# A change to a kernel

A Trainium2 kernel in Tile. Each change is traced through the code before it is run; then its result is given, and at the end why.

## The inputs

From the reference program:

~~~python
D_MODEL = 2048
BATCH = 1
SEQ = 256
DEPTH = 2
HEAD_DIM = 128
ATTN_WIDTH = D_MODEL // 2
N_Q_HEADS = ATTN_WIDTH // HEAD_DIM
N_KV_HEADS = max(1, N_Q_HEADS // 4)
GQA_GROUP = N_Q_HEADS // N_KV_HEADS
KV_WIDTH = N_KV_HEADS * HEAD_DIM
WINDOW = 128
BLOCK = 128
GMLP_WIDTH = D_MODEL - ATTN_WIDTH
GMLP_HEAD_DIM = 128
N_GMLP_HEADS = GMLP_WIDTH // GMLP_HEAD_DIM
CHUNK = 128
IN_WIDTH = ATTN_WIDTH + 2 * KV_WIDTH + 2 * GMLP_WIDTH
D_FF = 5632
CONV_WIDTH = 3
ROPE_THETA = 10000.0
EPS = 1e-6
MASK_VALUE = -1e30
DEPTH_2 = 1
CTX_LEN = 256
GRID_W = 64
N_MOD = 6
D_MIX = D_MODEL
HY_W = D_MIX // 2
HY_GROUPS = 8
HY_ORDER = 2
HY_PROJ = (HY_ORDER + 1) * HY_W
HY_CONV = 3
HY_POS_EMB = 33
HY_FILT_H = 64
HY_TARGET = 1e-2
HY_FAST = 0.3
HY_SLOW = 1.5
SSD_W = D_MIX - HY_W
SSD_HEADDIM = 64
SSD_HEADS = SSD_W // SSD_HEADDIM
SSD_GROUPS = 2
SSD_HPG = SSD_HEADS // SSD_GROUPS
SSD_STATE = 128
SSD_CONV = 3
SSD_CHUNK = 128
SSD_XBC = SSD_W + 2 * SSD_GROUPS * SSD_STATE
def setup_inputs(seed=0):
    out = dict(first_inputs(seed))
    for name, value in second_inputs(seed + 1).items():
        if name != "x":
            out[name + "_2"] = value
    return out
def setup_inputs(seed=0):
    import zlib
    import numpy as np
    out = dict(_drawn_inputs(seed))
    spreads = {}
    factors = {'norm1_g': 3.058,
     'q_norm_g': 8.0,
     'k_norm_g': 8.0,
     'sink': 8.0,
     'sgu_ln_g': 8.0,
     'sgu_ln_b': 8.0,
     'b_s': 7.067,
     'attn_out_g': 5.664,
     'sgu_out_g': 5.943,
     'norm2_g': 5.311,
     'conv_b': 8.0,
     'ctx_2': 6.403,
     'c_ctx_2': 8.0,
     'norm1_w_2': 11.172,
     'hy_conv_b_2': 37.171,
     'filt_freq_2': 2.672,
     'hy_norm_w_2': 56.856,
     'ssd_conv_b_2': 64.0,
     'ssd_d_2': 64.0,
     'ssd_norm_w_2': 56.0,
     'norm2_w_2': 11.215}
    for name, (base, spread) in spreads.items():
        noise = np.random.default_rng([zlib.crc32(name.encode()), seed]).standard_normal(out[name].shape)
        drawn = base * np.exp(spread * noise) if base else spread * noise
        out[name] = jnp.asarray(drawn.astype(out[name].dtype))
    for name, factor in factors.items():
        out[name] = (out[name] * factor).astype(out[name].dtype)
    return out
~~~

## The kernel

This version passes the check below. Parts that the changes do not touch are left out, as marked.

~~~python
import math
from contextlib import ExitStack
import numpy as np
import concourse.bass as bass
import concourse.tile as tile
from concourse import mybir
F32 = mybir.dt.float32
F32R = mybir.dt.float32r
ALU = mybir.AluOpType
AF = mybir.ActivationFunctionType
AX = mybir.AxisListType
PSUM = bass.MemoryType.PSUM
P = 128
T = 256
D = 2048
KT = D // P
NH = 8
FF_T = 44
EPS = 1e-6
UNIT = 16
HALF = 8
MAGIC = 12582912.0
TWO_PI = (6.28125, 0.0019350051879882812, 3.0199159819e-07)
PI_LO = 3.1415925
RAW_BUFS = 3
HI_BUFS = 5
LO_BUFS = 4
HI_AHEAD = 4
LO_AHEAD = 3
MM_BUFS = 5
WO_FIRST = 8
LEAD_IN = (4, 2)
LEAD_O = 3
LEAD_UP = 2
LEAD_DOWN = 2
DOWN_MERGED = True
ADA_UP = 0.17
ADA_DOWN = 0.5
FFN_PIECES = [(0, 15), (15, 30), (30, 44)]
def tiles(w, ks, ms):
    K, M = w.shape
    v = w.reshape(K // P, P, M // P, P)
    return v[ks, :, ms, :]
def order_a(m_list, k_list):
    ks = [k for m in m_list for k in k_list]
    ms = [m for m in m_list for k in k_list]
    return ks, ms
def order_b(m_list, k_list):
    ks = [k for k in k_list for m in m_list]
    ms = [m for k in k_list for m in m_list]
    return ks, ms
def order_m(m_list, k_list, first):
    a, b = order_b(m_list[:first], k_list)
    c, d = order_a(m_list[first:], k_list)
    return a + c, b + d
# ... lines 56 to 84 left out
def units_of(a, ks, ms):
    t = tiles(a, np.array(ks), np.array(ms))
    return t.reshape(-1, UNIT, P, P).transpose(0, 2, 1, 3).reshape(-1, P, UNIT * P)
def cols(v):
    v = np.asarray(v, np.float32).reshape(-1, P)
    return v.T
PV = {}
def _pv(name, n):
    PV[name] = (PV["_n"], n)
    PV["_n"] += n
PV["_n"] = 0
for _l in range(2):
    for _n, _c in (
# ... lines 98 to 108 left out
def host(inp):
# ... lines 110 to 125 left out
    out["ctxT"] = np.ascontiguousarray(f["ctx_2"][0].T.reshape(KT, P, T).transpose(1, 0, 2))
    pv = np.zeros((P, PV["_n"]), np.float32)
    def put(name, v):
        o, n = PV[name]
        pv[:, o:o + n] = cols(v)
    for l in range(2):
        for n in ("norm1_g", "norm2_g", "attn_out_g", "sgu_out_g", "q_norm_g", "k_norm_g", "sgu_ln_g", "sgu_ln_b", "conv_b"):
# ... lines 133 to 148 left out
    put("ssd_d", np.repeat(f["ssd_d_2"][0], 64))
    out["pv"] = pv
    bc = lambda v: np.ascontiguousarray(np.broadcast_to(np.asarray(v, np.float32).reshape(1, -1), (P, v.size)))
    out["sink"] = bc(f["sink"].reshape(-1))
    out["bs"] = np.stack([bc(f["b_s"][l]) for l in range(2)])
    out["wsT"] = np.ascontiguousarray(f["w_s"].transpose(0, 3, 1, 2)).reshape(2, P, NH * P)
    out["cvec"] = np.stack([bc(f["c_2"][0]), bc(f["c_ctx_2"])])
    out["dtv"] = np.concatenate([bc(f["dt_bias_2"][0]), bc(f["a_log_2"][0])], axis=1)
# ... lines 157 to 166 left out
def constants():
# ... lines 168 to 173 left out
    s = np.sin(ang).T
    o["rope"] = np.concatenate([np.concatenate([c, c], 0), np.concatenate([s, -s], 0)], 1).astype(np.float32)
    i = np.arange(T)[:, None]
    j = np.arange(T)[None, :]
    m = np.where(np.abs(i - j) <= 128, 0.0, -1e30).astype(np.float32)
    o["mask"] = np.ascontiguousarray(m.reshape(2, P, T).transpose(1, 0, 2))
    o["ident"] = np.eye(P, dtype=np.float32)
    L = T
    w = 2 * np.pi * (np.arange(L) + 0.5) / (2 * L)
# ... lines 183 to 204 left out
def wait(n):
    for _ in range(n):
        yield
def late(n, g):
    yield from wait(n)
    yield from g
class Act:
    def __init__(self, t):
        self.t = t
        self.pend = set()
class Stream:
    def __init__(self, k, units):
        self.k = k
        self.units = units
        self.raw = {}
        self.his = {}
        self.dma_pos = 0
        self.hi_done = 0
        self.lo_done = 0
        self.cur = None
        self.cur_id = -1
        self.off = HALF
        self.halves = {}
        self.limit = 1 << 30
    def pump_dma(self, upto=1 << 30, after=None):
        nc = self.k.nc
        while self.dma_pos < min(self.units, self.lo_done // 2 + RAW_BUFS, upto):
            t = self.k.p_raw.tile([P, UNIT * P], F32, tag="raw", name="raw")
            w = self.k.i["wst"][self.dma_pos]
            if self.dma_pos == 0:
                h = HALF * P
                nc.sync.dma_start(out=t[:, :h], in_=w[:, :h])
                if after is not None:
                    after()
                nc.sync.dma_start(out=t[:, h:], in_=w[:, h:])
            else:
                nc.sync.dma_start(out=t, in_=w)
            self.raw[self.dma_pos] = t
            self.dma_pos += 1
    def emit_hi(self):
        u, half = divmod(self.hi_done, 2)
        if u >= self.units:
            return False
        self.pump_dma()
        sl = self.raw[u][:, half * HALF * P:(half + 1) * HALF * P]
        hi = self.k.p_hi.tile([P, HALF, P], F32R, tag="hi", name="hi")
        self.k.nc.scalar.copy(out=hi.rearrange("p a b -> p (a b)"), in_=sl)
        self.his[self.hi_done] = (hi, sl)
        self.hi_done += 1
        return True
    def emit_lo(self):
        if self.lo_done >= 2 * self.units:
            return False
        u, half = divmod(self.lo_done, 2)
        hi, sl = self.his.pop(self.lo_done)
        lo = self.k.p_lo.tile([P, HALF, P], F32R, tag="lo", name="lo")
# ... lines 261 to 266 left out
        if half == 1:
            self.raw.pop(u)
            self.pump_dma()
        return True
    def prefetch(self, cur):
        while self.hi_done < min(cur + HI_AHEAD, self.limit):
            if not self.emit_hi():
                break
        while self.lo_done < min(cur + LO_AHEAD, self.limit, self.hi_done):
            if not self.emit_lo():
                break
    def advance(self):
        self.halves.pop(self.cur_id, None)
        self.cur_id += 1
        self.prefetch(self.cur_id)
        self.cur = self.halves[self.cur_id]
        self.off = 0
    def tile(self, n=1):
        if self.off == HALF:
            self.advance()
        if self.off % 4 == 0:
            self.k.tick()
        o = self.off
        self.off += n
        hi, lo = self.cur
        return (
            hi[:, o:o + n].rearrange("p a b -> p (a b)"),
            lo[:, o:o + n].rearrange("p a b -> p (a b)"),
        )
class Prog:
    def __init__(self, tc, i, o, ctx):
        self.tc = tc
        self.nc = tc.nc
        self.i = i
        self.o = o
        self.ctx = ctx
        self.gens = []
        self.flags = set()
        self.rate = 0.0
    def pool(self, name, bufs=1, space=None, ctx=None):
        kw = {"space": space} if space is not None else {}
        return (ctx or self.ctx).enter_context(self.tc.tile_pool(name=name, bufs=bufs, **kw))
    def add(self, g):
        self.gens.append(g)
        return g
    def tick(self):
        for g in list(self.gens):
            try:
                next(g)
            except StopIteration:
                self.gens.remove(g)
    def drain(self, g=None):
        n = 0
        while self.gens if g is None else g in self.gens:
            self.tick()
            n += 1
            assert n < 10000
    def until(self, *names):
        while not all(n in self.flags for n in names):
            yield
    def need(self, act, k):
        n = 0
        while k in act.pend:
            self.tick()
            n += 1
            assert n < 10000, k
    def setup(self, units):
# ... lines 334 to 340 left out
        self.x = self.p_act.tile([P, KT, T], F32, name="x")
        self.u = [Act(self.p_act.tile([P, KT, 2, T], F32R, name=f"u{n}")) for n in range(2)]
        c = self.p_const
        self.pv = c.tile([P, PV["_n"]], F32, name="pv")
        self.ident = c.tile([P, P], F32, name="ident")
        self.ones = c.tile([P, P], F32, name="ones")
        self.eps = c.tile([P, 1], F32, name="eps")
        self.warm = c.tile([P, 1], F32, name="warm")
        self.acc = c.tile([P, T], F32, name="acc")
        self.vx = c.tile([P, T], F32, name="vx")
        self.rx = c.tile([P, T], F32, name="rx")
        self.vn = c.tile([P, 2], F32, name="vn")
        self.rn = c.tile([P, 2], F32, name="rn")
        self.mod = c.tile([P, 2, 96, 2], F32, name="mod")
        self.hdn = c.tile([64, T], F32, name="hdn")
        self.st = Stream(self, units)
    def col(self, name, j=0):
        o, n = PV[name]
        return self.pv[:, o + j:o + j + 1]
    def mmps(self):
        return self.p_mm.tile([P, 512], F32, tag="mm", name="mm")
    def aux(self):
        return self.p_aux.tile([P, 512], F32, tag="aux", name="aux")
    def mm3(self, d, hi, lo, act, k, first, last):
        nc = self.nc
        self.need(act, k)
        a = act.t[:, k]
        nc.tensor.matmul(d, lhsT=hi, rhs=a[:, 0], start=first, stop=False)
        nc.tensor.matmul(d, lhsT=hi, rhs=a[:, 1], start=False, stop=False)
        nc.tensor.matmul(d, lhsT=lo, rhs=a[:, 0], start=False, stop=last)
    def mm_a(self, ps, act, k, first, last, merged=False, dst=0):
        nc = self.nc
        hi, lo = self.st.tile()
        if merged:
            self.mm3(ps[:, dst * T:(dst + 1) * T], hi, lo, act, k, first, last)
            return
        self.need(act, k)
        a = act.t[:, k]
        nc.tensor.matmul(ps, lhsT=hi, rhs=a.rearrange("p a b -> p (a b)"), start=first, stop=False)
        nc.tensor.matmul(ps[:, T:2 * T], lhsT=lo, rhs=a[:, 0], start=False, stop=last)
    def mm_b(self, pss, act, k, n, first, last):
        nc = self.nc
        hi, lo = self.st.tile(n)
        self.need(act, k)
        for h in range(2):
            ps = pss[h][:, :n * P]
            ah = act.t[:, k, 0, h * P:(h + 1) * P]
            al = act.t[:, k, 1, h * P:(h + 1) * P]
            nc.tensor.matmul(ps, lhsT=ah, rhs=hi, start=first, stop=False)
            nc.tensor.matmul(ps, lhsT=ah, rhs=lo, start=False, stop=False)
            nc.tensor.matmul(ps, lhsT=al, rhs=hi, start=False, stop=last)
    def gemm_a(self, act, ks=range(KT), merged=False):
        return self.gemm_m(1, act, ks, merged)[0]
    def gemm_m(self, count, act, ks=range(KT), merged=False):
        pss = [self.mmps() for _ in range(count)]
        ks = list(ks)
        for n, k in enumerate(ks):
            for ps in pss:
                self.mm_a(ps, act, k, n == 0, n == len(ks) - 1, merged)
        return pss
    def put_hi(self, act, k, src, scale=None):
        nc = self.nc
        d = act.t[:, k, 0]
        if scale is None:
            nc.scalar.copy(out=d, in_=src)
        else:
            nc.scalar.activation(out=d, in_=src, func=AF.Copy, scale=scale)
    def put_lo(self, act, k, src, scale=None):
        nc = self.nc
        d = act.t[:, k]
        if scale is None:
            nc.vector.tensor_tensor(out=d[:, 1], in0=src, in1=d[:, 0].bitcast(F32), op=ALU.subtract)
        else:
            nc.vector.scalar_tensor_tensor(
                out=d[:, 1], in0=src, scalar=scale, in1=d[:, 0].bitcast(F32), op0=ALU.mult, op1=ALU.subtract
            )
        act.pend.discard(k)
    def sq(self, pool, src, first, acc):
        if first:
            self.nc.scalar.activation(out=acc, in_=src, func=AF.Square)
            return None
        s = pool.tile([P, T], F32, tag="sq", name="sq", bufs=2)
        self.nc.scalar.activation(out=s, in_=src, func=AF.Square)
        return s
    def sq_add(self, s, acc):
        if s is not None:
            self.nc.vector.tensor_tensor(out=acc, in0=acc, in1=s, op=ALU.add)
    def norm(self, name, r, acc, n, v=None, nat=None):
        nc = self.nc
        self.flags.discard(name)
        ps = self.aux()
        nc.tensor.matmul(ps[:, :T], lhsT=self.ones, rhs=acc, start=True, stop=True)
        w = T
        if nat is not None:
            for h in range(2):
                nc.tensor.matmul(
                    ps[:, T + h:T + h + 1], lhsT=acc[:, h * P:(h + 1) * P], rhs=self.ones[:, 0:1], start=True, stop=True
                )
        yield
        nc.scalar.activation(out=r, in_=ps[:, :T], func=AF.Sqrt, scale=1.0 / n, bias=self.eps)
        if nat is not None:
            rn, vn = nat
            nc.scalar.activation(out=rn, in_=ps[:, T:T + 2], func=AF.Sqrt, scale=1.0 / n, bias=self.eps)
            nc.vector.tensor_scalar(
                out=vn, in0=ps[:, T:T + 2], scalar1=1.0 / n, scalar2=EPS, op0=ALU.mult, op1=ALU.add
            )
        if v is not None:
            nc.vector.tensor_scalar(out=v, in0=ps[:, :T], scalar1=1.0 / n, scalar2=EPS, op0=ALU.mult, op1=ALU.add)
        yield
        nc.vector.reciprocal(out=r, in_=r)
        if nat is not None:
            nc.vector.reciprocal(out=rn, in_=rn)
        self.flags.add(name)
    def warm_sqrt(self):
        self.nc.scalar.activation(out=self.warm, in_=self.eps, func=AF.Sqrt)
    def load_x(self):
        nc = self.nc
        nc.gpsimd.memset(self.ones, 1.0)
        nc.gpsimd.memset(self.eps, EPS)
        o, n = PV["norm1_g0"]
        assert o == 0
        nc.scalar.dma_start(out=self.pv[:, 0:n], in_=self.i["pv"][:, 0:n])
        xq = lambda q: nc.sync.dma_start(out=self.x[:, 2 * q:2 * q + 2], in_=self.i["xT"][:, 2 * q:2 * q + 2])
        xq(0)
        self.st.pump_dma(1, after=lambda: xq(1))
        xq(2)
        self.st.pump_dma(2)
        for q in (3, 4, 5):
            xq(q)
        self.st.pump_dma(3)
        for q in (6, 7):
            xq(q)
        nc.sync.dma_start(out=self.pv[:, n:], in_=self.i["pv"][:, n:])
        nc.sync.dma_start(out=self.ident, in_=self.i["ident"])
        self.u[0].pend = set(range(KT))
        self.st.limit = 2
        self.add(self.first_norm())
    def first_norm(self):
        nc = self.nc
        for k in range(KT):
            xk = self.x[:, k]
            g = self.col("norm1_g0", k)
            self.put_hi(self.u[0], k, xk, scale=g)
            self.put_lo(self.u[0], k, xk, scale=g)
            self.st.limit += 1
            if k % 2 == 0:
                yield
        self.st.limit = 1 << 30
        for k in range(KT):
            xk = self.x[:, k]
            if k == 0:
                nc.scalar.activation(out=self.acc, in_=xk, func=AF.Square)
            else:
                s = (self.vx, self.rx)[k % 2]
                nc.scalar.activation(out=s, in_=xk, func=AF.Square)
                yield
                nc.vector.tensor_tensor(out=self.acc, in0=self.acc, in1=s, op=ALU.add)
                yield
        yield from wait(2)
        yield from self.norm("nx", self.rx, self.acc, D, v=self.vx, nat=(self.rn, self.vn))
    def mixer(self, l, ps0):
        nc = self.nc
        u0, u1 = self.u
        with ExitStack() as ctx:
            p = self.pool(f"mix{l}", ctx=ctx)
            rope = p.tile([P, 512], F32, name="rope")
            mask = p.tile([P, 2, T], F32, name="mask")
            sink = p.tile([P, NH], F32, name="sink")
            qb = p.tile([P, NH, P], F32, name="qb")
            wsT = p.tile([P, NH, P], F32, name="wsT")
            nc.sync.dma_start(out=rope, in_=self.i["rope"])
            nc.sync.dma_start(out=mask, in_=self.i["mask"])
            nc.sync.dma_start(out=sink, in_=self.i["sink"][:, l * NH:(l + 1) * NH])
            nc.sync.dma_start(out=qb, in_=self.i["bs"][l].rearrange("p (h q) -> p h q", h=NH))
            nc.sync.dma_start(out=wsT, in_=self.i["wsT"][l].rearrange("p (h q) -> p h q", h=NH))
            kg = p.tile([P, 512], F32, tag="pt", name="kg", bufs=1)
            qrot = p.tile([P, NH, T], F32, name="qrot")
            kn = p.tile([P, 2, T], F32, name="kn")
            v = p.tile([P, 2, T], F32, name="v")
            gv = p.tile([P, 2, NH * P], F32, name="gv")
            qs = p.tile([P, 2, NH], F32, name="qs")
            acca = p.tile([P, T], F32, name="acca")
            accs = p.tile([P, T], F32, name="accs")
            fl = lambda n: f"{n}.{l}"
            def tmp(tag, bufs=2):
                return p.tile([P, T], F32, tag=tag, name=tag, bufs=bufs)
            def qk(ps, h, is_q):
                c1 = tmp("c1")
                s = tmp("s", 3)
                nc.scalar.copy(out=c1, in_=ps[:, T:])
                yield
                nc.vector.tensor_tensor(out=s, in0=ps[:, :T], in1=c1, op=ALU.add)
                yield from wait(2)
                cg = rope if is_q else kg
                if is_q and h >= 6:
                    yield from self.until(fl(f"k{h - 6}"))
                sq = tmp("sq")
                nc.scalar.activation(out=sq, in_=s, func=AF.Square)
                dst = qrot[:, h]
                t2 = tmp("t2")
                nc.vector.tensor_tensor(out=dst, in0=s, in1=cg[:, :T], op=ALU.mult)
                nc.vector.tensor_tensor(out=t2[0:64], in0=s[64:128], in1=cg[64:128, T:], op=ALU.mult)
                nc.vector.tensor_tensor(out=t2[64:128], in0=s[0:64], in1=cg[0:64, T:], op=ALU.mult)
                nc.vector.tensor_tensor(out=dst, in0=dst, in1=t2, op=ALU.add)
                yield from wait(2)
                a = self.aux()
                if is_q:
                    for b in range(2):
                        nc.tensor.matmul(
                            a[:, b:b + 1], lhsT=sq[:, b * P:(b + 1) * P], rhs=self.ones[:, 0:1], start=True, stop=True
                        )
                    yield
                    nc.vector.tensor_copy(out=qs[:, :, h], in_=a[:, 0:2])
                    self.flags.add(fl(f"q{h}"))
                    return
                nc.tensor.matmul(a[:, :T], lhsT=self.ones, rhs=sq, start=True, stop=True)
                yield
                w = kn[:, h - 6]
                nc.vector.tensor_scalar(out=w, in0=a[:, :T], scalar1=1.0 / P, scalar2=None, op0=ALU.mult)
                yield from self.until("nx")
                nc.vector.scalar_tensor_tensor(out=w, in0=self.vx, scalar=EPS, in1=w, op0=ALU.mult, op1=ALU.add)
                yield from wait(2)
# ... lines 563 to 565 left out
                nc.vector.tensor_tensor(out=w, in0=qrot[:, h], in1=w, op=ALU.mult)
                self.flags.add(fl(f"k{h - 6}"))
            def v_ev(pss):
                for b in range(2):
                    nc.scalar.activation(out=v[:, b], in_=pss[b][:, :T], func=AF.Copy, scale=self.rn[:, b:b + 1])
                self.flags.add(fl("v"))
                return
                yield
            def quad(g, b):
                s = p.tile([P, 4, T], F32, tag="s4", name="s4", bufs=1)
                for h2 in range(2):
# ... lines 577 to 583 left out
                    for hh in (2 * h2, 2 * h2 + 1):
                        h = 4 * g + hh
                        nc.vector.scalar_tensor_tensor(
                            out=s[:, hh], in0=a[:, (hh % 2) * T:(hh % 2 + 1) * T], scalar=qs[:, b, h:h + 1],
                            in1=mask[:, b], op0=ALU.mult, op1=ALU.add,
                        )
                mx = p.tile([P, 4], F32, tag="mx", name="mx", bufs=2)
                es = p.tile([P, 4], F32, tag="es", name="es", bufs=2)
                den = p.tile([P, 4], F32, tag="den", name="den", bufs=2)
                yield
                nc.vector.tensor_reduce(out=mx, in_=s, axis=AX.X, op=ALU.max)
                nc.vector.tensor_tensor(out=mx, in0=mx, in1=sink[:, 4 * g:4 * g + 4], op=ALU.max)
                nc.vector.tensor_tensor(out=es, in0=sink[:, 4 * g:4 * g + 4], in1=mx, op=ALU.subtract)
                nc.vector.tensor_scalar(out=mx, in0=mx, scalar1=-1.0, scalar2=None, op0=ALU.mult)
                yield from wait(2)
# ... lines 599 to 611 left out
                pt = p.tile([P, 2, 4, P], F32, tag="pt", name="pt", bufs=1)
                for kb in range(2):
                    a = self.aux()
                    for hh in range(4):
                        nc.tensor.transpose(a[:, hh * P:(hh + 1) * P], s[:, hh, kb * P:(kb + 1) * P], self.ident)
                    yield
                    nc.scalar.copy(out=pt[:, kb].rearrange("p a b -> p (a b)"), in_=a)
                self.flags.add(fl(f"t{g}{b}"))
                yield from wait(2)
                a = self.aux()
# ... lines 622 to 629 left out
                q4 = p.tile([P, 4, P], F32, tag="pt", name="q4", bufs=1)
# ... lines 631 to 638 left out
                for hh in range(4):
# ... lines 640 to 649 left out
                    if b == 1:
                        u1.pend.discard(h)
                self.flags.add(fl(f"o{g}{b}"))
            def attention():
                yield from self.until(*[fl(f"q{h}") for h in range(8)], fl("k0"), fl("k1"), fl("v"))
                e = p.tile([P, 2], F32, name="qe")
                nc.vector.tensor_scalar(out=e, in0=self.vn, scalar1=EPS, scalar2=None, op0=ALU.mult)
# ... lines 657 to 663 left out
                for g in range(2):
                    for b in range(2):
                        self.add(quad(g, b))
                        yield from self.until(fl(f"t{g}{b}"))
                yield from self.until(fl("o11"))
                yield from wait(2)
                yield from self.norm(fl("ra"), acca, acca, NH * P)
            def gate_bias():
                for j in range(2):
                    a = self.aux()
                    nc.tensor.matmul(
                        a, lhsT=self.ones, rhs=wsT[:, 4 * j:4 * j + 4].rearrange("p a b -> p (a b)"), start=True, stop=True
                    )
                    yield
                    for hh in range(4):
                        h = 4 * j + hh
                        nc.vector.scalar_tensor_tensor(
                            out=qb[:, h], in0=a[:, hh * P:(hh + 1) * P], scalar=self.col(f"sgu_ln_b{l}", h), in1=qb[:, h],
                            op0=ALU.mult, op1=ALU.add,
                        )
                    yield
            def gv_ev(pss, n):
# ... lines 686 to 694 left out
                rr = p.tile([P, 2], F32, name="rr")
                mvs = []
                for b in range(2):
                    st = p.tile([P, 2, 6], F32, tag="bn", name="bn", bufs=2)
                    mv = p.tile([P, 2], F32, tag="mv", name="mv", bufs=2)
                    for m in range(2):
                        nc.vector.bn_stats(out=st[:, m], in_=gv[:, b, m * 512:(m + 1) * 512])
                    nc.vector.bn_aggr(out=mv, in_=st)
                    mvs.append(mv)
                yield from wait(2)
# ... lines 705 to 708 left out
                for b in range(2):
# ... lines 710 to 712 left out
                    )
                self.flags.add(fl("ln"))
            def gu_ev(ps, h):
                c1 = tmp("c1")
# ... lines 717 to 722 left out
                nc.scalar.activation(out=s, in_=s, func=AF.Gelu_apprx_tanh)
                while fl("ln") not in self.flags:
                    yield
                    if fl("ln") in self.flags:
                        yield from wait(2)
                a = self.aux()
                for c in range(2):
                    nc.tensor.matmul(
                        a[:, c * P:(c + 1) * P], lhsT=gv[:, c, h * P:(h + 1) * P], rhs=wsT[:, h], start=True, stop=True
                    )
                yield
                t = p.tile([P, 2, P], F32, tag="t2", name="t2", bufs=2)
                for c in range(2):
                    nc.vector.scalar_tensor_tensor(
                        out=t[:, c], in0=a[:, c * P:(c + 1) * P], scalar=self.col(f"sgu_ln_g{l}", h), in1=qb[:, h],
                        op0=ALU.mult, op1=ALU.add,
                    )
                nc.vector.tensor_tensor(out=s, in0=s, in1=t.rearrange("p a b -> p (a b)"), op=ALU.mult)
                yield from wait(2)
                gcol = self.col(f"sgu_out_g{l}", h)
                self.put_hi(u1, 8 + h, s, scale=gcol)
                q = self.sq(p, s, h == 0, accs)
                yield
                self.put_lo(u1, 8 + h, s, scale=gcol)
                self.sq_add(q, accs)
                if h == NH - 1:
                    yield from wait(2)
                    yield from self.norm(fl("rs"), accs, accs, NH * P)
            u1.pend = set(range(KT))
            def rope_gains():
                yield from wait(8 if l == 0 else 0)
                nc.vector.tensor_scalar(out=kg, in0=rope, scalar1=self.col(f"k_norm_g{l}"), scalar2=None, op0=ALU.mult)
                nc.vector.tensor_scalar(out=rope, in0=rope, scalar1=self.col(f"q_norm_g{l}"), scalar2=None, op0=ALU.mult)
            self.add(rope_gains())
            if l == 0:
                ps0 = self.gemm_m(LEAD_IN[0], u0)
            else:
                self.add(self.norm("nx", self.rx, self.acc, D, v=self.vx, nat=(self.rn, self.vn)))
            for j in range(10):
                n = 2 * j if ps0 else 0
                ps = ps0.pop(0) if ps0 else self.gemm_a(u0)
                if j < 2:
                    self.add(late(n, qk(ps, 6 + j, False)))
                else:
                    self.add(late(n, qk(ps, j - 2, True)))
            pss = [self.mmps(), self.mmps()]
            for k in range(KT):
                self.mm_b(pss, u0, k, 2, k == 0, k == KT - 1)
            self.add(v_ev(pss))
            self.add(gate_bias())
            self.add(attention())
            for n in range(2):
                pss = [self.mmps(), self.mmps()]
                for k in range(KT):
                    self.mm_b(pss, u0, k, 4, k == 0, k == KT - 1)
# ... lines 778 to 781 left out
            def wo_ev(ps, m):
                yield from self.until(fl("ra"), fl("rs"))
                xm = self.x[:, m]
                for d, r in ((0, acca), (1, accs)):
# ... lines 786 to 794 left out
                self.sq_add(q, self.acc)
            self.flags.discard("nx")
            m = 0
            while m < 16:
# ... lines 799 to 811 left out
    def ffn(self, l, next_gain, ps0):
        nc = self.nc
        u0, u1 = self.u
        with ExitStack() as ctx:
            p = self.pool(f"ffn{l}", ctx=ctx)
            self.add(self.ada(p, l))
            def up_ev(ps, c, res, j):
                h = p.tile([P, T], F32, tag="h", name="h", bufs=3)
                a = p.tile([P, T], F32, tag="a", name="a", bufs=4)
                yield from self.until("nx")
                nc.vector.tensor_tensor(out=h, in0=ps[:, :T], in1=self.rx, op=ALU.mult)
                yield from wait(2)
# ... lines 824 to 836 left out
                if len(res) == 1:
                    yield from wait(2)
                    nc.scalar.activation(out=a, in_=a, func=AF.Silu)
                    self.flags.add((l, c))
                    return
                yield from self.until((l, c - FF_T))
                g = res[0]
                nc.vector.tensor_tensor(out=g, in0=g, in1=a, op=ALU.mult)
# ... lines 845 to 848 left out
            def down_ev(ps, m, last):
                xm = self.x[:, m]
                nc.vector.tensor_tensor(out=xm, in0=xm, in1=ps[:, :T], op=ALU.add)
                if not DOWN_MERGED:
                    nc.vector.tensor_tensor(out=xm, in0=xm, in1=ps[:, T:], op=ALU.add)
                if not last:
                    return
                yield from wait(2)
                if next_gain is not None:
                    self.put_hi(u0, m, xm, scale=self.col(next_gain, m))
                q = self.sq(p, xm, m == 0, self.acc)
                yield
                if next_gain is not None:
                    self.put_lo(u0, m, xm, scale=self.col(next_gain, m))
                self.sq_add(q, self.acc)
            for pi, (j0, j1) in enumerate(FFN_PIECES):
# ... lines 865 to 872 left out
                for j in range(j0, j1):
                    res = []
                    for c in (j, FF_T + j):
                        ps = ps0.pop(0) if ps0 else self.gemm_a(u0, merged=True)
                        if not res:
                            u1.pend.add(j - j0)
                        self.add(up_ev(ps, c, res, j - j0))
# ... lines 880 to 883 left out
                while m < 16:
                    for ps in self.gemm_m(LEAD_DOWN if m == 0 else 1, u1, range(j1 - j0), merged=DOWN_MERGED):
                        if last and m == 0 and next_gain is not None:
                            u0.pend = set(range(KT))
                        self.add(down_ev(ps, m, last))
                        m += 1
            self.warm_sqrt()
            self.flags.discard("nx")
            pss = self.gemm_m(LEAD_IN[1], u0) if l == 0 else None
            self.drain()
            return pss
    def ada(self, p, l):
# ... lines 896 to 898 left out
        sc = p.tile([P, na, D], F32, name="sc")
        nc.sync.dma_start(out=sc, in_=self.i["cvec"][0:na].rearrange("a p d -> p a d"))
        ring = {}
        nxt = 0
        def load():
            nonlocal nxt
            if nxt < len(js):
                t = p.tile([P, D], F32, tag="ad", name="ad", bufs=2)
                nc.sync.dma_start(out=t, in_=self.i["ada"][js[nxt]])
                ring[js[nxt]] = t
                nxt += 1
# ... lines 910 to 920 left out
        for j in js:
            raw = ring.pop(j)
            for hf in range(2):
                for a in range(na):
# ... lines 925 to 928 left out
                    junk = p.tile([P, D // 2], F32, tag="junk", name="junk", bufs=1)
# ... lines 930 to 936 left out
    def modulation(self, a, chunk, dst):
        nc = self.nc
        o, _ = PV["b_ada"]
        m = self.mod[:, a, 16 * chunk:16 * chunk + 16]
        nc.vector.tensor_tensor(out=dst, in0=m[:, :, 0], in1=m[:, :, 1], op=ALU.add)
        nc.vector.tensor_tensor(
            out=dst, in0=dst, in1=self.pv[:, o + 16 * chunk:o + 16 * chunk + 16], op=ALU.add,
        )
    def gain(self, a, chunk, wname, dst):
        o, _ = PV[wname]
        self.modulation(a, chunk, dst)
        self.nc.vector.scalar_tensor_tensor(
            out=dst, in0=dst, scalar=1.0, in1=self.pv[:, o:o + 16], op0=ALU.add, op1=ALU.mult
        )
    def ctx_stats(self, p):
        nc = self.nc
        self.accc = p.tile([P, T], F32, name="accc")
        self.gc = p.tile([P, KT], F32, name="gc")
        self.shc = p.tile([P, KT], F32, name="shc")
        for q in range(4):
            cx = p.tile([P, 4, T], F32, tag="cx", name="cx", bufs=2)
            nc.sync.dma_start(out=cx, in_=self.i["ctxT"][:, 4 * q:4 * q + 4])
            for _ in range(8):
                yield
# ... lines 961 to 967 left out
    def ctx_norm(self, p):
        nc = self.nc
        u0 = self.u[0]
        yield from self.until("nc")
        self.gain(1, 1, "norm1_w", self.gc)
        self.modulation(1, 0, self.shc)
        for q in range(4):
            cx = p.tile([P, 4, T], F32, tag="cx", name="cx", bufs=2)
            nc.sync.dma_start(out=cx, in_=self.i["ctxT"][:, 4 * q:4 * q + 4])
            for _ in range(4):
                yield
            for k in range(4):
                t = p.tile([P, T], F32, tag="ct", name="ct", bufs=2)
# ... lines 981 to 989 left out
    def filter_mlp(self, p):
        nc = self.nc
        fw = p.tile([64, 131], F32, name="fw")
        ft = p.tile([33, T], F32, name="ft")
        nc.sync.dma_start(out=fw, in_=self.i["fw12"])
        nc.sync.dma_start(out=ft, in_=self.i["feats"])
        yield from wait(16)
        src = ft
        for n in range(2):
# ... lines 999 to 1002 left out
            y = p.tile([64, T], F32, tag="fy", name="fy", bufs=2)
            kk = p.tile([64, T], F32, tag="fk", name="fk", bufs=1)
# ... lines 1005 to 1022 left out
    def conv(self, ps, c, pre, a, rows):
        nc = self.nc
        w = T // rows
        av = a.rearrange("p (r w) -> p r w", r=rows)
        pv = ps.rearrange("p (r w) -> p r w", r=rows)
        nc.scalar.activation(
            out=a, in_=ps, func=AF.Identity, scale=self.col(f"{pre}_w1", c), bias=self.col(f"{pre}_b", c)
        )
        yield
        nc.vector.scalar_tensor_tensor(
            out=av[:, :, 1:w], in0=pv[:, :, 0:w - 1], scalar=self.col(f"{pre}_w0", c), in1=av[:, :, 1:w],
            op0=ALU.mult, op1=ALU.add,
        )
        nc.vector.scalar_tensor_tensor(
            out=av[:, :, 0:w - 1], in0=pv[:, :, 1:w], scalar=self.col(f"{pre}_w2", c), in1=av[:, :, 0:w - 1],
            op0=ALU.mult, op1=ALU.add,
        )
    def norm_all(self, p, act, g, sh, burst, per):
# ... lines 1041 to 1045 left out
        for k in range(KT + 2):
            if k < KT:
                t = p.tile([P, T], F32, tag="t2", name="t2", bufs=4)
# ... lines 1049 to 1062 left out
    def block2(self):
        with ExitStack() as ctx:
            p = self.pool("b2", ctx=ctx)
            g1 = p.tile([P, KT], F32, name="g1")
            with ExitStack() as ctx2:
                pp = self.pool("ssd", ctx=ctx2)
                held = self.ssd(pp, g1)
            with ExitStack() as ctx2:
                pp = self.pool("hy", ctx=ctx2)
                self.hyena(pp, g1, held)
    def ssd(self, pp, g1):
        nc = self.nc
        u0, u1 = self.u
        st_ = self.st
        xs = pp.tile([P, 8, T], F32, name="xs")
        cT = pp.tile([P, 2, T], F32, name="cT")
        bT = pp.tile([P, 2, T], F32, name="bT")
        st = pp.tile([P, 2, 2, 512], F32, name="st")
        dtl = pp.tile([P, 2, 32], F32, name="dtl")
        acs = pp.tile([P, 2, 32], F32, name="acs")
        acT = pp.tile([32, T], F32, name="acT")
        tri = pp.tile([P, 2, 2, T + 1], F32, name="tri")
        with ExitStack() as ctx3:
            pc = self.pool("ctx", ctx=ctx3)
            gl = pc.tile([P, KT], F32, name="gl")
            shl = pc.tile([P, KT], F32, name="shl")
            self.gain(0, 1, "norm1_w", gl)
            self.modulation(0, 0, shl)
            self.modulation(0, 2, g1)
            st_.limit = st_.cur_id + 1 + 4
            st_.prefetch(st_.cur_id + 1)
            self.add(self.norm_all(pc, u1, gl, shl, 3, 2))
            self.tick()
            wd = pc.tile([P, KT, 32], F32, tag="xw", name="wd", bufs=1)
            dtv = pc.tile([P, 64], F32, name="dtv")
# ... lines 1098 to 1100 left out
            wdh = pc.tile([P, KT, 32], F32R, name="wdh")
            wdl = pc.tile([P, KT, 32], F32R, name="wdl")
            bcn = pc.tile([P, 2, 2, P], F32, name="bcn")
            xcn = pc.tile([P, 2, 8 * P], F32, name="xcn")
            dt4 = pc.tile([P, 4, 32], F32, name="dt4")
            dta = pc.tile([P, 4, 32], F32, name="dta")
            wct = pc.tile([P, 2, 32], F32, name="wct")
            def lat_ev(ps, m):
                if m < 8:
                    dst = xs[:, m]
                elif m < 10:
                    dst = bT[:, m - 8]
                else:
                    dst = cT[:, m - 10]
                yield from self.conv(ps[:, :T], m, "ssd", dst, 4)
                yield
                nc.scalar.activation(out=dst, in_=dst, func=AF.Silu)
                self.flags.add(f"lat{m}")
            def ctx_ev(ps, m):
                a = pc.tile([P, T], F32, tag="ca", name="ca", bufs=2)
# ... lines 1121 to 1125 left out
                for b in range(2):
                    nc.tensor.transpose(q[:, b * P:(b + 1) * P], a[:, b * P:(b + 1) * P], self.ident)
                yield
                dst = xcn[:, :, m * P:(m + 1) * P] if m < 8 else bcn[:, :, m - 8]
                nc.scalar.copy(out=dst, in_=q[:, :T].rearrange("p (a b) -> p a b", a=2))
                self.flags.add(f"ctx{m}")
            def dt_gen():
                for _ in range(4):
# ... lines 1134 to 1150 left out
                sp = lambda nm: pc.tile([P, 4, 32], F32, tag=nm, name=nm, bufs=1)
# ... lines 1152 to 1183 left out
                def cums(base, off, strict):
                    for lt in range(2):
                        for d in range(2):
                            js = [j for j in range(2) if j == lt or (j < lt) == ((d == 0) != strict)]
                            m = 1 - d if strict else d
                            o = 1 - d
                            for n, j in enumerate(js):
                                nc.tensor.matmul(
                                    a[:, base + lt * 32 + d * 16:base + lt * 32 + d * 16 + 16],
                                    lhsT=tri[:, m, j, lt * P + o:lt * P + o + P],
                                    rhs=dta[:, off + j, d * 16:d * 16 + 16], start=n == 0, stop=n == len(js) - 1,
                                )
# ... lines 1196 to 1203 left out
                for lt in range(2):
                    nc.tensor.transpose(b[:32, lt * P:(lt + 1) * P], acs[:, lt], self.ident)
                yield
                nc.vector.tensor_copy(out=acT, in_=b[:32, :T])
                self.flags.add("dt")
            def states():
                yield from self.until("dt", *[f"ctx{m}" for m in range(10)])
                for d in range(2):
                    pss = [self.mmps(), self.mmps()]
                    for s in range(2):
                        xw = pc.tile([P, 16, 64], F32, tag="xw", name="xw", bufs=1)
# ... lines 1215 to 1225 left out
                    for g in range(2):
                        nc.scalar.copy(out=st[:, d, g], in_=pss[g])
            views = []
            for m in (8, 9):
                ps = self.mmps()
                for k in range(KT):
                    hi, lo = st_.tile()
# ... lines 1233 to 1243 left out
            views = None
            st_.limit = 1 << 30
            self.add(dt_gen())
            for m in range(8):
                pl = self.mmps()
                for k in range(KT):
                    hi, lo = st_.tile()
# ... lines 1251 to 1260 left out
        with ExitStack() as ctx3:
            pc = self.pool("lat", ctx=ctx3)
            xn = pc.tile([P, 2, 8 * P], F32, name="xn")
            gm = pc.tile([P, 2, 2, 384], F32, name="gm")
            accg = [self.vx, self.rx]
            def prep():
                def trans(s, q):
                    a = self.aux()
                    for j in range(4):
                        nc.tensor.transpose(a[:, j * P:(j + 1) * P], xs[:, 4 * q + j, s * P:(s + 1) * P], self.ident)
                    yield
                    nc.scalar.copy(out=xn[:, s, q * 512:(q + 1) * 512], in_=a)
                for g in range(2):
# ... lines 1274 to 1285 left out
                    for s in range(2):
                        yield from trans(s, g)
                    self.flags.add(f"prep{g}")
            def pair(j):
                g = j // 4
# ... lines 1291 to 1293 left out
                sel = pc.tile([32, 2, P], F32, tag="sel", name="sel", bufs=1)
# ... lines 1295 to 1300 left out
                def bc(hh):
                    h = 2 * j + hh
                    a = self.aux()
                    for d in range(2):
                        r = d * 16 + h
                        nc.tensor.matmul(
                            a[:, d * T:(d + 1) * T], lhsT=self.ident[:32, r:r + 1].to_broadcast([32, P]), rhs=acT,
                            start=True, stop=True,
                        )
                    return a
                def diff(hh, a):
                    h = 2 * j + hh
                    e = pc.tile([P, 2, 384], F32, tag="e", name="e", bufs=2)
                    for d, s, l0, l1, off in parts:
                        nc.vector.tensor_scalar(
                            out=e[:, d, off:off + l1 - l0], in0=a[:, d * T + l0:d * T + l1],
                            scalar1=acs[:, s, d * 16 + h:d * 16 + h + 1], scalar2=0.0, op0=ALU.subtract, op1=ALU.min,
                        )
                    return e
                def weigh(hh, e):
                    h = 2 * j + hh
                    for d, s, l0, l1, off in parts:
                        nc.vector.scalar_tensor_tensor(
                            out=e[:, d, off:off + l1 - l0], in0=e[:, d, off:off + l1 - l0],
                            scalar=dtl[:, s, d * 16 + h:d * 16 + h + 1], in1=gm[:, g, d, off:off + l1 - l0],
                            op0=ALU.mult, op1=ALU.mult,
                        )
                def mix(hh, e):
                    h = 2 * j + hh
                    for n, (d, s, l0, l1, off) in enumerate((parts[0], parts[3], parts[1], parts[2])):
                        nc.tensor.matmul(
                            py[hh * 64:(hh + 1) * 64, l0:l1], lhsT=xn[:, s, h * 64:(h + 1) * 64],
                            rhs=e[:, d, off:off + l1 - l0], start=n == 0, stop=n == 3,
                        )
# ... lines 1335 to 1354 left out
                ef = pc.tile([P, 512], F32, tag="ef", name="ef", bufs=1)
# ... lines 1356 to 1368 left out
            def zg_ev(ps, j):
                g = j // 4
                z = pc.tile([P, T], F32, tag="z", name="z", bufs=2)
# ... lines 1372 to 1404 left out
    def hyena(self, pp, g1, held):
        nc = self.nc
        u0, u1 = self.u
        dft = pp.tile([P, 2, 512], F32, name="dft")
        idft = pp.tile([P, 4, T], F32, name="idft")
        nc.scalar.dma_start(out=dft, in_=self.i["dft"])
        nc.scalar.dma_start(out=idft, in_=self.i["idft"])
        def filt(c, res):
            f3 = pp.tile([64, 512], F32, tag="f3", name="f3", bufs=1)
            wn = pp.tile([P, 2, 2 * P], F32, tag="wn", name="wn", bufs=1)
# ... lines 1415 to 1417 left out
            hw = pp.tile([P, 2, 2, 2, P], F32, tag="hw", name="hw", bufs=1)
            pm = pp.tile([P, 2, 2, 2, P], F32, tag="pm", name="pm", bufs=1)
            kf = pp.tile([P, 2, 2, 2, P], F32, tag="kf", name="kf", bufs=3)
            rn = pp.tile([P, 2], F32, tag="rn", name="rn", bufs=3)
# ... lines 1422 to 1458 left out
        def convs(ps, c, i, res):
            a = pp.tile([P, T], F32, tag="hc", name="hc", bufs=7)
            res.append(a)
            yield from self.conv(ps[:, :T], i * 8 + c, "hy", a, 4)
            self.flags.add(f"hc{c}.{i}")
        def hy(c, fres, cres):
# ... lines 1465 to 1468 left out
            for o in range(2):
# ... lines 1470 to 1472 left out
                zb = pp.tile([P, T], F32, tag="zb", name="zb", bufs=2)
                nc.scalar.activation(out=zb, in_=z, func=AF.Copy, scale=self.col(f"hy_bias{o}", c))
                yield
                zn = pp.tile([P, 2, P], F32, tag="zn", name="zn", bufs=2)
# ... lines 1477 to 1485 left out
                ta = pp.tile([P, 2, 2, P], F32, tag="ta", name="ta", bufs=1)
                tb = pp.tile([P, 2, 2, P], F32, tag="tb", name="tb", bufs=1)
# ... lines 1488 to 1491 left out
                y = pp.tile([P, 4, P], F32, tag="y", name="y", bufs=1)
# ... lines 1493 to 1507 left out
            sq = pp.tile([P, T], F32, tag="hq", name="hq", bufs=1)
# ... lines 1509 to 1538 left out
        def wout_ev(ps, m):
            xm = self.x[:, m]
            nc.vector.scalar_tensor_tensor(
                out=xm, in0=ps, scalar=g1[:, m:m + 1], in1=xm, op0=ALU.mult, op1=ALU.add
            )
            yield
            s = self.sq(pp, xm, m == 0, self.acc)
            yield
            self.sq_add(s, self.acc)
# ... lines 1548 to 1550 left out
        for m in range(nf):
            for k in range(8, 16):
                hi, lo = self.st.tile()
                self.mm3(pss[m], hi, lo, u0, k, k == 8 and m % 2 == 0, False)
        for m in range(nf):
            for k in range(8):
                hi, lo = self.st.tile()
# ... lines 1558 to 1567 left out
    def mlp(self):
        nc = self.nc
        u0, u1 = self.u
        with ExitStack() as ctx:
            p = self.pool("mlp", ctx=ctx)
            g2 = p.tile([P, KT], F32, name="g2")
            gl = p.tile([P, KT], F32, name="gl2")
            shl = p.tile([P, KT], F32, name="shl2")
# ... lines 1576 to 1580 left out
            def up_ev(ps, j):
                c1 = p.tile([P, T], F32, tag="c1", name="c1", bufs=2)
                s = p.tile([P, T], F32, tag="s", name="s", bufs=4)
                nc.scalar.copy(out=c1, in_=ps[:, T:])
                yield
                nc.vector.tensor_tensor(out=s, in0=ps[:, :T], in1=c1, op=ALU.add)
                nc.vector.scalar_tensor_tensor(out=s, in0=s, scalar=0.0, in1=s, op0=ALU.max, op1=ALU.mult)
                yield from wait(2)
                self.put_hi(u0, j, s)
                yield
                self.put_lo(u0, j, s)
            def down_ev(ps, m, last):
                xm = self.x[:, m]
                for h in range(2):
                    nc.vector.scalar_tensor_tensor(
                        out=xm, in0=ps[:, h * T:(h + 1) * T], scalar=g2[:, m:m + 1], in1=xm, op0=ALU.mult, op1=ALU.add
                    )
                if last:
                    yield from wait(2 if m < 15 else 0)
                    s = self.sq(p, xm, m == 0, self.acc)
                    yield
                    self.sq_add(s, self.acc)
# ... lines 1603 to 1641 left out
def kernel(**inputs):
# ... lines 1643 to 1646 left out
    i = {
        n: nc.dram_tensor(f"in_{n}", a.shape, mybir.dt.from_np(a.dtype), kind="ExternalInput").ap()
        for n, a in arrays.items()
    }
    o = {"out": nc.dram_tensor("out", (P, KT, T), F32, kind="ExternalOutput").ap()}
# ... lines 1652 to 1657 left out
~~~

## The check

Each version is built for the chip and then run in the instruction-level simulator with its race detector on. The run must end, and the outputs must be finite and agree with the reference within bounds. A version can fail by a data race, a semaphore race, a deadlock, NaN or inf, wrong values, a read of memory that it has not written, or a refusal by the build. The simulator fills memory that was never written with NaN and refuses most reads of bytes that still belong to an earlier tile. Tile gives a tile its slot at its first write; tiles of one tag take their slots in the order in which the code first writes them, while other ready work may be reordered; a deadlock over slots is found when the kernel is built.

## Change 1, to the kernel above

~~~diff
--- before.py
+++ after.py
@@ -226,16 +226,15 @@
         self.off = HALF
         self.halves = {}
         self.limit = 1 << 30
-    def pump_dma(self, upto=1 << 30, after=None):
+    def pump_dma(self, upto=1 << 30, split=None):
         nc = self.k.nc
         while self.dma_pos < min(self.units, self.lo_done // 2 + RAW_BUFS, upto):
             t = self.k.p_raw.tile([P, UNIT * P], F32, tag="raw", name="raw")
             w = self.k.i["wst"][self.dma_pos]
-            if self.dma_pos == 0:
+            if split is not None:
                 h = HALF * P
                 nc.sync.dma_start(out=t[:, :h], in_=w[:, :h])
-                if after is not None:
-                    after()
+                split()
                 nc.sync.dma_start(out=t[:, h:], in_=w[:, h:])
             else:
                 nc.sync.dma_start(out=t, in_=w)
@@ -462,16 +461,13 @@
         nc.scalar.dma_start(out=self.pv[:, 0:n], in_=self.i["pv"][:, 0:n])
         xq = lambda q: nc.sync.dma_start(out=self.x[:, 2 * q:2 * q + 2], in_=self.i["xT"][:, 2 * q:2 * q + 2])
         xq(0)
-        self.st.pump_dma(1, after=lambda: xq(1))
+        self.st.pump_dma(1, split=lambda: xq(1))
         xq(2)
-        self.st.pump_dma(2)
-        for q in (3, 4, 5):
-            xq(q)
-        self.st.pump_dma(3)
-        for q in (6, 7):
-            xq(q)
-        nc.sync.dma_start(out=self.pv[:, n:], in_=self.i["pv"][:, n:])
-        nc.sync.dma_start(out=self.ident, in_=self.i["ident"])
+        self.st.pump_dma(2, split=lambda: xq(3))
+        xq(4)
+        self.st.pump_dma(3, split=lambda: xq(5))
+        xq(6)
+        xq(7)
         self.u[0].pend = set(range(KT))
         self.st.limit = 2
         self.add(self.first_norm())
@@ -482,7 +478,7 @@
             g = self.col("norm1_g0", k)
             self.put_hi(self.u[0], k, xk, scale=g)
             self.put_lo(self.u[0], k, xk, scale=g)
-            self.st.limit += 1
+            self.st.limit = 2 + (k + 1) // 2
             if k % 2 == 0:
                 yield
         self.st.limit = 1 << 30
@@ -508,11 +504,6 @@
             sink = p.tile([P, NH], F32, name="sink")
             qb = p.tile([P, NH, P], F32, name="qb")
             wsT = p.tile([P, NH, P], F32, name="wsT")
-            nc.sync.dma_start(out=rope, in_=self.i["rope"])
-            nc.sync.dma_start(out=mask, in_=self.i["mask"])
-            nc.sync.dma_start(out=sink, in_=self.i["sink"][:, l * NH:(l + 1) * NH])
-            nc.sync.dma_start(out=qb, in_=self.i["bs"][l].rearrange("p (h q) -> p h q", h=NH))
-            nc.sync.dma_start(out=wsT, in_=self.i["wsT"][l].rearrange("p (h q) -> p h q", h=NH))
             kg = p.tile([P, 512], F32, tag="pt", name="kg", bufs=1)
             qrot = p.tile([P, NH, T], F32, name="qrot")
             kn = p.tile([P, 2, T], F32, name="kn")
@@ -749,11 +740,21 @@
                     yield from wait(2)
                     yield from self.norm(fl("rs"), accs, accs, NH * P)
             u1.pend = set(range(KT))
-            def rope_gains():
-                yield from wait(8 if l == 0 else 0)
+            def consts():
+                if l == 0:
+                    yield from wait(5)
+                    o, n = PV["norm1_g0"]
+                    nc.sync.dma_start(out=self.pv[:, n:], in_=self.i["pv"][:, n:])
+                    nc.sync.dma_start(out=self.ident, in_=self.i["ident"])
+                nc.sync.dma_start(out=rope, in_=self.i["rope"])
+                nc.sync.dma_start(out=mask, in_=self.i["mask"])
+                nc.sync.dma_start(out=sink, in_=self.i["sink"][:, l * NH:(l + 1) * NH])
+                nc.sync.dma_start(out=qb, in_=self.i["bs"][l].rearrange("p (h q) -> p h q", h=NH))
+                nc.sync.dma_start(out=wsT, in_=self.i["wsT"][l].rearrange("p (h q) -> p h q", h=NH))
+                yield from wait(6)
                 nc.vector.tensor_scalar(out=kg, in0=rope, scalar1=self.col(f"k_norm_g{l}"), scalar2=None, op0=ALU.mult)
                 nc.vector.tensor_scalar(out=rope, in0=rope, scalar1=self.col(f"q_norm_g{l}"), scalar2=None, op0=ALU.mult)
-            self.add(rope_gains())
+            self.add(consts())
             if l == 0:
                 ps0 = self.gemm_m(LEAD_IN[0], u0)
             else:
~~~

### Trace

1. The hunks in order.
 - `pump_dma`: the `after` argument becomes `split`; any unit pumped with it is loaded in two halves. It touches tag `raw` and sync-queue DMAs.
 - `load_x`: units 0, 1 and 2 are each split around `xq(1)`, `xq(3)` and `xq(5)`. The loads of `pv[:, n:]` and `ident` leave this place.
 - `first_norm`: `st.limit` goes from `+= 1` to `2 + (k + 1) // 2`.
 - `mixer`, top: the five DMAs into `rope`, `mask`, `sink`, `qb`, `wsT` leave.
 - `mixer`, below: `rope_gains` becomes `consts`, which issues the moved DMAs, then `yield from wait(6)`, then writes `kg` (tag `pt`, bufs 1) and rewrites `rope`.

2. `pump_dma` trips. The bound is `min(self.units, self.lo_done // 2 + RAW_BUFS, upto)` with `lo_done` 0 and RAW_BUFS 3, so upto 1, 2, 3 gives one trip each. Each call writes columns 0:1024 and 1024:2048 of its own `raw` tile, and calls its lambda once. The x pieces issued are 0, 1, 2, 3, 4, 5, 6, 7, every one once, all before `self.add(self.first_norm())`. Later `self.pump_dma()` calls pass `split=None` and take the whole-tile branch. Both halves of a `raw` tile are written before `emit_hi` reads `self.raw[u]`. This closes.

3. Can the slower limit starve `advance`, leaving `self.halves[self.cur_id]` absent? `gemm_m(4, u0)` takes four tiles per k, so a half of 8 tiles spans two k. Halves 0 and 1 are covered by the initial limit 2. Half 2 is requested only after the eighth tile of half 1, whose `self.need(act, 3)` returned; `put_lo` for k=3 runs in the same generator step as `self.st.limit = 2 + (3 + 1) // 2` = 4, so 4 halves are allowed and 3 are needed. In general, half h follows k = 2h-1, with limit at least 2 + h against h + 1 needed. The last, h = 7, has limit at least 9. The limit does not stop the stream. The body of `emit_lo` that fills `halves` is partly left out.

4. Moved `pv[:, n:]` and `ident`, layer 0. `consts` yields 5 times, issues the DMAs at its tick 6, and yields through tick 11. The gains run at tick 12. `gemm_m(4, u0)` makes 64 calls of `st.tile()`, ticking at offsets 0 and 4 of each half: 16 ticks, plus any from `need`. So the gains, and the loads before them, are emitted before the first `qk` is added. `first_norm` reads only `self.col("norm1_g0", k)`, which the scalar-queue load still covers. Its `norm` uses `ones`, `eps`, `acc`. The printed `gate_bias`, the transposes and the ffn come later still. Layer 0 closes on the 16 ticks.

5. Layer 1 timing of `consts`. There the `if l == 0` part is skipped. Tick 1 issues the five DMAs and stops at the first yield of `wait(6)`; ticks 2 to 6 use up the other five yields; tick 7 writes `kg` and `rope`. The old `rope_gains` had `wait(8 if l == 0 else 0)`, so at layer 1 it wrote `kg` at tick 1.

6. Does any reader of `kg` come before tick 7? In layer 1 the code does `self.add(consts())`, then adds `self.norm("nx", ...)`, and enters the loop without ticking. `ffn(0)` returns `self.gemm_m(LEAD_IN[1], u0)`, which is two PSUM tiles, after `self.drain()`. `program`, which passes this on, is left out, but `mixer(self, l, ps0)` takes such a list and nothing else in the print consumes those two outputs.
 - j=0: `ps0` has two entries, n = 0, `ps0.pop(0)`; `late(0, qk(ps, 6, False))` is added, no tick.
 - j=1: n = 2, `ps0.pop(0)`; `late(2, qk(ps, 7, False))` is added, no tick.
 - j=2: `self.gemm_a(u0)` starts the ticks, four per 16 tiles.

7. Run `qk(ps, 6, False)` from there. Tick 1: `scalar.copy(out=c1, ...)`, yield. Tick 2: the add into `s`, first yield of `wait(2)`. Tick 3: second yield. Tick 4: `cg = rope if is_q else kg` picks `kg`; the `until` guard is only for `is_q and h >= 6`. Then `nc.vector.tensor_tensor(out=dst, in0=s, in1=cg[:, :T], op=ALU.mult)` reads `kg`, and the two `t2` products read `cg[64:128, T:]` and `cg[0:64, T:]`. Head 7 is two ticks later, at tick 6, also ahead of tick 7.

8. Could something put the write first anyway? `consts` stands ahead of `qk` in `self.gens`, but that decides only the order within one tick; the gap is three whole ticks. `kg` is a fresh tile of this layer's pool, so layer 0's gains are not its contents. Dependencies follow the order in which code emits accesses: a read emitted at tick 4 cannot depend on a write emitted at tick 7. The write becomes one that must come after the read. No printed line closes this.

9. What the read meets: a tile without a prior write, whose bytes are either untouched (NaN) or still belong to an earlier tile of an ended pool. Either way the first fault is the read itself, before NaN would spread through `qrot` and `kn` to the outputs. A refusal already at the build is a smaller possibility, since a tile gets its slot at first write.

10. Remaining places. In layer 1 `rope` is read by the q heads: head 0 (j=2) is added after the four ticks of `gemm_a` and reads `rope` at its own fourth tick, global tick 8, after the rewrite at 7. `sink`, `mask`, `qb`, `wsT` are loaded at tick 1, ahead of `gate_bias` and `attention`. These close.

11. Weighing: the DMA splitting, the limit and the layer 0 loads hold. The layer 1 read of `kg` at tick 4 against its write at tick 7 is fixed by emission order on every schedule, given that the two lead tiles are passed in. The forecast is a failure by a read of memory not yet written.

Verdict before the run: it reads memory that it has not written, or goes out of bounds (chance of passing: 4 in 100).

### Result

The version read memory that it had not written, or went out of bounds.

~~~text
RuntimeError: Attempt to read data for sbuf tensor kg_12171 (id: 1438) accessed memory that's potentially conflicting with
  - sc_3242 (line 900, 
~~~

## Trying a fix

Steps 6 and 7 found it: kg_12171 (id: 1438) is layer 1's `kg`, and `sc_3242`, at line 900, is `ada`'s earlier tile, where the message is cut. The six yields must stay in layer 0 only, so that `consts` writes `kg` on its first tick in layer 1.

~~~diff
--- before.py
+++ after.py
@@ -752,5 +752,5 @@
                 nc.sync.dma_start(out=qb, in_=self.i["bs"][l].rearrange("p (h q) -> p h q", h=NH))
                 nc.sync.dma_start(out=wsT, in_=self.i["wsT"][l].rearrange("p (h q) -> p h q", h=NH))
-                yield from wait(6)
+                yield from wait(6 if l == 0 else 0)
                 nc.vector.tensor_scalar(out=kg, in0=rope, scalar1=self.col(f"k_norm_g{l}"), scalar2=None, op0=ALU.mult)
                 nc.vector.tensor_scalar(out=rope, in0=rope, scalar1=self.col(f"q_norm_g{l}"), scalar2=None, op0=ALU.mult)
~~~

In layer 1 the loads and both gains are now emitted on tick 1, before head 6 reads `kg` at tick 4 and head 7 at tick 6; the multiply is ordered after the load of `rope`. Layer 0 keeps its gains at tick 12, inside the 16 ticks of the lead. No tile or space is added. The remaining risk is a left-out reader of the moved loads, which the first fault need not have hidden. Chance of passing: 94 in 100.

The patched version passed the check.

The pass bears out `wait(6 if l == 0 else 0)` as a cure; the patched version was not run on a chip. The patch gives up the yields between the load of `rope` and the gains in layer 1. The cause's "must stay in layer 0 only" is too strong: by the tick count up to three yields there would do, since `consts` stands ahead of `qk` in `self.gens`.

## Why change 1 failed

The deciding rule comes from the code's emission order, by which a read cannot depend on a write emitted after it, and from the check's stated refusal of another tile's bytes. Before the change, `wait(8 if l == 0 else 0)` put layer 1's gains at tick 1.

By the code, a chip would be harmed too: the k heads would be multiplied by leftover bytes. Not run.

The trace in hindsight. The forecast was right. Steps 5 to 8 decided it, and their ticks hold on a recount: write at 7, reads at 4 and 6.

Step 6 rested on a caller that is left out for the two lead tiles reaching `mixer`. The result supports this: without them, head 6 would be added after the four ticks of `gemm_a` and read at tick 8, after the write. That head 6 makes the reported read is likely; the message names no instruction.

Step 9 left two cases open, untouched bytes or an earlier tile's; the message settles it as the latter. It also settles the doubt about a refusal at the build, since the read itself was refused. Step 3 left the filling of `halves` to the partly left-out `emit_lo`. The trace named no second fault, and the new limit and the split loads stand unchanged in the patched version, which passed.

To carry over. When a generator that writes a shared tile gains yields, count its ticks to the write against each reader's ticks to the read for every layer, including the layer whose lead outputs let readers start with no tick in between.
